# A change to a kernel

A Trainium2 kernel in Tile for eight cores. Each change is traced through the code before it is run; then its result is given, and at the end why.

## The inputs

From the reference program:

~~~python
D_MODEL = 1024
BATCH = 1
SEQ = 2048
DEPTH = 1
D_MIX = D_MODEL
D_A = D_MIX // 4
D_B = D_MIX // 4
D_C = D_MIX // 2
A_HEADS = 4
A_HEAD_DIM = D_A // A_HEADS
SGU_CHUNK = 128
CONV_WIDTH = 31
C_HEADS = 4
C_HEAD_DIM = D_C // C_HEADS
HGRN_CHUNK = 64
LN_EPS = 1e-5
DEEPNORM_ALPHA = (2 * DEPTH) ** 0.25
DEEPNORM_BETA = (8 * DEPTH) ** -0.25
SPLIT_SIZES = (D_A, D_A, D_A, D_B, D_B, D_B, D_C, D_C, D_C, D_C)
D_IN = 3 * D_A + 3 * D_B + 4 * D_C
kernel_name = "hybrid_sgu_conformer_hgrn2_deepnorm"
_first_inputs = setup_float32
_narrow_inputs = setup_float32
~~~

The reference program's inputs, by name, type and shape, before any split over the cores:

~~~text
x: bfloat16 [1, 2048, 1024]
w_in: bfloat16 [1, 1024, 3584]
sgu_ln_g: bfloat16 [1, 256]
sgu_ln_b: bfloat16 [1, 256]
sgu_w: bfloat16 [1, 4, 128, 128]
sgu_b: bfloat16 [1, 4, 128]
conv_w: bfloat16 [1, 31, 256]
conv_b: bfloat16 [1, 256]
conv_ln_g: bfloat16 [1, 256]
conv_ln_b: bfloat16 [1, 256]
hgrn_lb: bfloat16 [1, 512]
hgrn_norm_g: bfloat16 [1, 512]
w_out: bfloat16 [1, 1024, 1024]
post_ln_g: bfloat16 [1, 1024]
post_ln_b: bfloat16 [1, 1024]
~~~

## The kernel

This version passes the check below. Lines that stand in the diff are not repeated here, as marked.

~~~python
import ml_dtypes
import numpy as np
import concourse.bass as bass
import concourse.tile as tile
from concourse import mybir
from concourse.libnrt import PhysicalAddress, get_dma_mask_from_physical
from concourse.replica_groups import logical_to_physical_core_id
F32 = mybir.dt.float32
BF = mybir.dt.bfloat16
U8 = mybir.dt.uint8
AF = mybir.ActivationFunctionType
ALU = mybir.AluOpType
ET = mybir.EngineType
ALPHA = 2.0 ** 0.25
EPS = 1e-5
GROUPS = [list(range(8))]
LEVELS = [1, 2, 4, 8, 16]
SEND_GROUPS = [[1, 4, 5], [2, 3, 6, 7]]
def input_shard_spec():
    return {}
def _consts():
    eye = np.eye(128, dtype=np.float32)
    m32 = np.zeros((128, 32), np.float32)
    m32[np.arange(128), np.arange(128) % 32] = 1.0
    f = np.concatenate([eye, np.triu(np.ones((128, 128), np.float32)), m32], axis=1).astype(ml_dtypes.bfloat16)
    m = np.zeros((128, len(LEVELS), 64), np.uint8)
    for li, h in enumerate(LEVELS):
        ts = [t for t in range(128) if (t // h) % 2 == 1]
        for j, t in enumerate(ts):
            lo = (t // (2 * h)) * 2 * h
            m[lo:lo + h, li, j] = 1
    mb = m.reshape(128, -1).view(ml_dtypes.bfloat16)
    return np.ascontiguousarray(np.concatenate([f, mb], axis=1))
def _route_to_rank0(arm, rank):
    base = arm.logical - arm.logical % 8
    dst = logical_to_physical_core_id(base, arm.node_id_4)
    src = logical_to_physical_core_id(base + rank, arm.node_id_4)
    return dst, get_dma_mask_from_physical(src, dst)
def kernel(tc, ins, outs):
    nc = tc.nc
    out = outs[0]
    x, w_in, w_out = ins["x"], ins["w_in"], ins["w_out"]
    v, s, g, te = nc.vector, nc.scalar, nc.gpsimd, nc.tensor
    NCST = 288 + len(LEVELS) * 32
    const_d = nc.inline_tensor(_consts(), name="const_c")
    with (
        tc.tile_pool(name="cst", bufs=1) as cst,
        tc.tile_pool(name="wts", bufs=1) as wts,
        tc.tile_pool(name="act", bufs=1) as act,
        tc.tile_pool(name="lvl", bufs=2) as lvl,
        tc.tile_pool(name="mp", bufs=3) as mp,
        tc.tile_pool(name="dr", bufs=1, space=bass.MemoryType.DRAM) as dr,
        tc.tile_pool(name="pj", bufs=2, space=bass.MemoryType.PSUM) as pj,
        tc.tile_pool(name="ps", bufs=2, space=bass.MemoryType.PSUM) as ps,
        tc.tile_pool(name="pz", bufs=1, space=bass.MemoryType.PSUM) as pz,
    ):
        kon = cst.tile([128, NCST], BF, name="kon")
        nc.scalar.dma_start(out=kon[:], in_=const_d[:, :])
# ... lines 59 to 64 stand in the diff
        cwr = cst.tile([64, 128], BF, name="cwr")
        v.memset(cwr[:].bitcast(F32), 0.0)
        vec = cst.tile([10, 128], BF, name="vec")
        for gi in range(8):
            na = 4 if gi < 7 else 3
            if gi % 2 == 0:
                eng = g
            else:
                eng = nc.scalar
            eng.dma_start(out=cwr[8 * gi:8 * gi + 8, 0:32 * na].rearrange("b (a c) -> b a c", c=32),
                          in_=ins["conv_w"][0, 4 * gi:4 * gi + na, :].rearrange("a (b c) -> b a c", c=32))
        g.dma_start(out=vec[0:2, :], in_=ins["conv_b"].rearrange("o (c p) -> (o c) p", p=128))
        g.dma_start(out=vec[2:4, :], in_=ins["conv_ln_g"].rearrange("o (c p) -> (o c) p", p=128))
        g.dma_start(out=vec[4:6, :], in_=ins["conv_ln_b"].rearrange("o (c p) -> (o c) p", p=128))
        g.dma_start(out=vec[6:10, :], in_=ins["hgrn_norm_g"].rearrange("o (c p) -> (o c) p", p=128))
        pid = nc.sync.partition_id()
        xrows = x.rearrange("b s d -> (b s) d")
        nc.sync.dma_start(out=xn[:, 0, :], in_=xrows[bass.ds(pid * 256, 128), :])
        nc.sync.dma_start(out=xn[:, 1, :], in_=xrows[bass.ds(pid * 256 + 128, 128), :])
# ... lines 84 to 101 stand in the diff
        v.memset(mhalf[:], -0.5)
        sfx = act.tile([128, 4, 258], F32, name="sfx")
        v.memset(sfx[:, :, 256:258], 1.0)
        hb = act.tile([128, 2, 292], BF, name="hb")
        v.memset(hb[:, :, 288:292].bitcast(F32), 0.0)
        pre_s = act.tile([128, 8, 64], BF, name="pre_s")
        v.memset(pre_s[:, 0, :].bitcast(F32), 0.0)
        suf = act.tile([128, 4, 256], F32, name="suf")
# ... lines 110 to 115 stand in the diff
        qq = act.tile([128, 4, 256], BF, name="qq")
        V = act.tile([128, 2, 512], BF, name="V")
        P = act.tile([128, 8, 128], BF, name="P")
        P01 = act.tile([128, 4, 128], BF, name="P01")
        msg = act.tile([128, 8, 66], BF, name="msg")
        got = act.tile([128, 8, 66], BF, name="got")
        run = act.tile([128, 7, 64], F32, name="run")
        Sb = act.tile([128, 8, 64], BF, name="Sb")
        sg = act.tile([128, 2, 288], BF, name="sg")
        yT = act.tile([128, 8, 256], BF, name="yT")
        agT = act.tile([128, 2, 256], BF, name="agT")
        bgT = act.tile([128, 2, 256], BF, name="bgT")
        cgT = act.tile([128, 4, 256], BF, name="cgT")
        hs = act.tile([128, 8, 286], BF, name="hs")
        vg = act.tile([128, 2, 256], BF, name="vg")
        vn = act.tile([128, 2, 256], BF, name="vn")
        uT = act.tile([128, 2, 256], BF, name="uT")
        wT = cst.tile([128, 4, 128], BF, name="wT")
        vT = cst.tile([128, 10], F32, name="vT")
        vga = cst.tile([128, 4], F32, name="vga")
        cb = act.tile([128, 2, 256], BF, name="cb")
        cen = act.tile([128, 2, 256], BF, name="cen")
        every = [wts.tile([128, 7, 1024], BF, name=f"every{t}") for t in range(2)]
        own = pid == 0
        orow = out.rearrange("b (r t p) d -> p (b r) t d", r=8, t=2)
        hdr = dr.tile([256, 292], BF, name="hdr")
        def projT(name, b0, nb, off=32, n=256, pool=None, tag="pj"):
            p = (pool or pj).tile([128, nb, n], F32, tag=tag, name="p_" + name)
            for b in range(nb):
                for k in range(8):
                    te.matmul(p[:, b, :], lhsT=wg[name][:, k, (b0 + b) * 128:(b0 + b + 1) * 128],
                              rhs=xT[:, k, off:off + n], start=(k == 0), stop=(k == 7))
            return p
        def projN(name, t, lo, n):
            p = pj.tile([128, n], F32, tag="pj", name="pn_" + name)
            for k in range(8):
                te.matmul(p[:], lhsT=xT[:, k, 32 + t * 128:160 + t * 128], rhs=wg[name][:, k, lo:lo + n],
                          start=(k == 0), stop=(k == 7))
# ... lines 154 to 178 stand in the diff
                        for k in range(4):
                            kx = half * 4 + k
# ... lines 181 to 196 stand in the diff
                v.tensor_scalar(out=cwT[:], in0=pw[:], scalar1=0.5, scalar2=None, op0=ALU.mult)
# ... lines 198 to 211 stand in the diff
                for u in range(2):
                    v.tensor_copy(out=msg[:, u::2, 64:66].bitcast(F32), in_=sfx[:, :, 0:1])
# ... lines 214 to 220 stand in the diff
                def up(h):
                    bv, nb = views(h), 128 // h
                    M = mp.tile([128, 4, 256], BF, name="M")
                    Ms[h] = M
                    Mv, prev, sufv, qv, kv = bv(M), bv(pre), bv(suf), bv(qT), bv(kT)
                    if h == 1:
                        g.tensor_copy(out=Mv[:, :, :, 0, :], in_=kv[:, :, :, 0, :])
                        g.tensor_copy(out=sufv[:, :, :, 0, :], in_=prev[:, :, :, 1, :])
                    else:
                        g.tensor_tensor(out=Mv[:, :, :, 0, :], in0=kv[:, :, :, 0, :], in1=sufv[:, :, :, 0, :], op=ALU.mult)
                    v.tensor_tensor(out=Mv[:, :, :, 1, :], in0=qv[:, :, :, 1, :], in1=prev[:, :, :, 1, :], op=ALU.mult)
                    if h < 128:
                        Tv = T[h][:].rearrange("p n (b two) -> p n b two", two=2)
                        if h > 1:
                            g.tensor_tensor(out=sufv[:, :, :, 0, :], in0=sufv[:, :, :, 0, :],
                                            in1=Tv[:, :, :, 1].unsqueeze(3).broadcast_to([128, 4, nb, h]), op=ALU.mult)
                        v.tensor_tensor(out=prev[:, :, :, 1, :], in0=prev[:, :, :, 1, :],
                                        in1=Tv[:, :, :, 0].unsqueeze(3).broadcast_to([128, 4, nb, h]), op=ALU.mult)
                    else:
                        v.tensor_tensor(out=qq[:, :, 0:128], in0=qT[:, :, 0:128], in1=pre[:, :, 0:128], op=ALU.mult)
                def gram(h):
                    M = Ms[h]
                    if h < 32:
                        pm = ps.tile([128, 8, 64], F32, tag="ps", name="p_m")
                        for t in range(2):
                            for hd in range(4):
                                r = M[:, hd, t * 128:(t + 1) * 128].rearrange("p (b two h) -> p b two h", two=2, h=h)[:, :, 1, :]
                                te.matmul(pm[:, t * 4 + hd, :], lhsT=M[:, hd, t * 128:(t + 1) * 128], rhs=r, start=True, stop=True)
                    elif h < 128:
                        pm = ps.tile([128, 8, 64], F32, tag="ps", name="p_m")
                        for b in range(64 // h):
                            lo = 2 * h * b
                            for t in range(2):
                                for hd in range(4):
                                    te.matmul(pm[lo:lo + h, t * 4 + hd, 0:h], lhsT=M[:, hd, t * 128 + lo:t * 128 + lo + h],
                                              rhs=M[:, hd, t * 128 + lo + h:t * 128 + lo + 2 * h], start=True, stop=True, tile_position=(0, lo))
                    else:
                        pm = ps.tile([128, 4, 128], F32, tag="ps", name="p_m2")
                        for hd in range(4):
                            te.matmul(pm[:, hd, :], lhsT=M[:, hd, 0:128], rhs=M[:, hd, 128:256], start=True, stop=True)
                    pend[h] = pm
                def merge(h):
                    pm = pend[h]
                    if h < 32:
                        Pv = P[:].rearrange("p n (b two h) -> p n b two h", two=2, h=h)[:, :, :, 1, :]
                        mk = maskt[:, LEVELS.index(h), :].rearrange("p (b h) -> p b h", h=h).unsqueeze(1).broadcast_to([128, 8, 64 // h, h])
                        v.copy_predicated(out=Pv, mask=mk, data=pm[:].rearrange("p n (b h) -> p n b h", h=h))
                    elif h < 128:
                        for b in range(64 // h):
                            lo = 2 * h * b
                            s.copy(out=P[lo:lo + h, :, lo + h:lo + 2 * h], in_=pm[lo:lo + h, :, 0:h])
                    else:
                        s.copy(out=P01[:], in_=pm[:])
                        for hd in range(4):
                            s.activation(out=qq[:, hd, 128:256], in_=Ms[128][:, hd, 128:256], func=AF.Copy, scale=T[128][:, hd, 0:1])
                def diag(t):
                    pd = ps.tile([128, 4, 128], F32, tag="ps", name="p_d")
# ... lines 278 to 288 stand in the diff
                        te.transpose(pk[:, hd * 2 + t, :], kk[:, hd, t * 128:(t + 1) * 128], ident)
# ... lines 290 to 370 stand in the diff
                for t in range(2):
                    st = act.tile([128, 6], F32, name=f"st{t}")
                    v.bn_stats(out=st[:], in_=vg[:, t, :])
# ... lines 374 to 390 stand in the diff
                        for i in range(4):
                            cb_ = c * 4 + i
                            te.matmul(pc[32 * i:32 * i + 32, c, :], lhsT=wst[:, gi * 8 + cb_, :], rhs=hs[:, cb_, 2 + 4 * gi:258 + 4 * gi],
# ... lines 394 to 399 stand in the diff
                    for t in range(2):
                        for hh in range(2):
                            hd = pr * 2 + hh
                            te.matmul(pm[64 * hh:64 * hh + 64, t, :], lhsT=vn[:, t, hd * 64:(hd + 1) * 64], rhs=wT[:, hd, :], start=True, stop=True)
                    pms.append(pm)
                for pr in range(2):
                    tmp = lvl.tile([128, 2, 128], BF, name="tmpa")
                    v.tensor_tensor(out=tmp[:], in0=pms[pr][:], in1=bsb[:, pr, :].unsqueeze(1).broadcast_to([128, 2, 128]), op=ALU.add)
                    v.tensor_tensor(out=yT[:, pr, :], in0=tmp[:].rearrange("p t c -> p (t c)"), in1=agT[:, pr, :], op=ALU.mult)
# ... lines 409 to 438 stand in the diff
                    p = ps.tile([128, 4, 128], F32, tag="ps", name="p_o")
                    for hd in range(4):
                        vs = slice(hd * 128, (hd + 1) * 128)
                        te.matmul(p[:, hd, :], lhsT=V[:, 0, vs], rhs=(P01 if t else P)[:, hd, :], start=True, stop=False, skip_group_check=True)
                        if t:
                            te.matmul(p[:, hd, :], lhsT=V[:, 1, vs], rhs=P[:, 4 + hd, :], start=False, stop=False, skip_group_check=True)
                        te.matmul(p[:, hd, :], lhsT=Sv[:, hd, :], rhs=qq[:, hd, t * 128:(t + 1) * 128], start=False, stop=True, skip_group_check=True)
                    po[t] = p
                def o_rms(t):
                    cs = slice(t * 128, (t + 1) * 128)
                    osq = lvl.tile([128, 4, 128], BF, name="osq")
                    s.activation(out=osq[:], in_=po[t][:], func=AF.Square)
                    og = lvl.tile([128, 4, 128], BF, name="og")
                    for hd in range(4):
                        v.scalar_tensor_tensor(out=og[:, hd, :], in0=po[t][:, hd, :], scalar=vga[:, hd:hd + 1], in1=cgT[:, hd, cs], op0=ALU.mult, op1=ALU.mult)
                    pr_ = pj.tile([128, 4, 128], F32, tag="pj", name="p_r")
                    te.matmul(pr_[:], lhsT=one_n[:], rhs=osq[:], start=True, stop=True)
                    r = lvl.tile([128, 4, 128], BF, name="rr")
                    rl = lvl.tile([128, 4, 128], F32, name="rl")
                    s.activation(out=rl[:], in_=pr_[:], func=AF.Ln, bias=epsc[:])
                    s.activation(out=r[:], in_=rl[:], func=AF.Exp, scale=-0.5)
                    v.tensor_tensor(out=yT[:, 4:8, cs], in0=og[:], in1=r[:], op=ALU.mult)
                def z_mm(t, ks, first=False, last=False):
                    for n in range(2):
                        if first:
                            zp[t, n] = pz.tile([128, 512], F32, tag=f"z{t}{n}", name="p_z")
                        p = zp[t, n]
                        for k in ks:
                            te.matmul(p[:], lhsT=yT[:, k, t * 128:(t + 1) * 128], rhs=wo[:, k, n * 512:(n + 1) * 512],
                                      start=(first and k == ks[0]), stop=(last and k == ks[-1]), skip_group_check=True)
                        if first:
                            for b in range(4):
                                te.matmul(p[:, b * 128:(b + 1) * 128], lhsT=xT[:, n * 4 + b, 32 + t * 128:160 + t * 128], rhs=ident,
                                          start=False, stop=False, skip_group_check=True)
                fst = [act.tile([128, 2, 6], F32, name=f"fst{t}") for t in range(2)]
                fmv = [act.tile([128, 2], F32, name=f"fmv{t}") for t in range(2)]
                def stats(t):
                    st, mv = fst[t], fmv[t]
                    for n in range(2):
                        v.bn_stats(out=st[:, n, :], in_=zp[t, n][:])
                    v.bn_aggr(out=mv[:], in_=st[:].rearrange("p a b -> p (a b)"))
                    v.tensor_scalar(out=mv[:, 1:2], in0=mv[:, 1:2], scalar1=EPS / ALPHA ** 2, scalar2=None, op0=ALU.add)
                    g.tensor_tensor(out=mv[:, 1:2], in0=mv[:, 1:2], in1=mhalf[:, 0:1], op=ALU.pow)
                    v.tensor_scalar(out=mv[:, 0:1], in0=mv[:, 0:1], scalar1=mv[:, 1:2], scalar2=-1.0, op0=ALU.mult, op1=ALU.mult)
                def norm(t):
                    mv = fmv[t]
                    nb_ = act.tile([128, 1024], BF, name=f"nb{t}")
                    for n in range(2):
                        sl = slice(n * 512, (n + 1) * 512)
                        s.activation(out=nb_[:, sl], in_=zp[t, n][:], func=AF.Identity, scale=mv[:, 1:2], bias=mv[:, 0:1])
                        v.tensor_tensor(out=nb_[:, sl], in0=nb_[:, sl], in1=pg[:, sl], op=ALU.mult)
                        v.tensor_tensor(out=nb_[:, sl], in0=nb_[:, sl], in1=pb[:, sl], op=ALU.add)
# ... lines 491 to 505 stand in the diff
            for t in range(2):
                for arm in tc.SwitchCoreId([ET.Pool], n=256):
                    r_ = arm.logical % 8
                    if r_ == 0:
                        if t == 0:
                            cc.wait_entry_barrier(synchronizes=[e[:] for e in every])
                        for gi, grp in enumerate(SEND_GROUPS):
                            n = sum(bin(_route_to_rank0(arm, q)[1]).count("1") for q in grp)
                            cc.wait_inc(cc.sems[2 + 2 * t + gi], n, acquire=[every[t][:, q - 1, :] for q in grp])
                        continue
                    dst, mask = _route_to_rank0(arm, r_)
                    pa = PhysicalAddress.from_phys(dst, node_id=arm.node_id_4)
                    gi = 0 if r_ in SEND_GROUPS[0] else 1
                    cc.remote_dma(every[t][:, r_ - 1, :], nbs[t][:], remote_sem=cc.sems[2 + 2 * t + gi], pid=pa.pnc, routing_id=pa.rid, dma_engine_mask=mask)
        for t in range(2):
            nc.sync.dma_start(out=orow[:, 0, t, :], in_=nbs[t][:], cond=own)
            nc.sync.dma_start(out=orow[:, 1, t, :], in_=every[t][:, 0, :], cond=own)
            nc.sync.dma_start(out=orow[:, 4:6, t, :], in_=every[t][:, 3:5, :], cond=own)
            nc.sync.dma_start(out=orow[:, 2:4, t, :], in_=every[t][:, 1:3, :], cond=own)
            nc.sync.dma_start(out=orow[:, 6:8, t, :], in_=every[t][:, 5:7, :], cond=own)
~~~

## The check

Each version is built for the chip and then run in the instruction-level simulator with its race detector on. The run must end, and the outputs must be finite and agree with the reference within bounds. A version can fail by a data race, a semaphore race, a deadlock, NaN or inf, wrong values, a read of memory that it has not written, or a refusal by the build. The simulator fills memory that was never written with NaN and refuses most reads of bytes that still belong to an earlier tile. Tile gives a tile its slot at its first write; tiles of one tag take their slots in the order in which the code first writes them, while other ready work may be reordered; a deadlock over slots is found when the kernel is built. The race detector takes semaphore waits and drains, with what follows from them, as order. Queue order serves between TensorE's matmuls and transposes, except in the row-tile case below; on another engine it does not order a compute instruction's write after an earlier compute instruction's read, whatever the distance. It also counts as data races, when nothing orders them, two engines on one PSUM bank and 32-partition quadrant, reads included; two matmuls from different row tiles of one tiling mode into one bank and quadrant; and two Pool instructions in which different Q7 cores both read or both write the same 16 partitions, the cores being counted from each operand's start partition. A wait on an engine's compute instruction covers its earlier compute instructions. Most reads of SBUF or PSUM bytes last written under another tensor's name are refused, padding included.

## Change 1, to the kernel above

~~~diff
--- before.py
+++ after.py
@@ -59,6 +59,8 @@
         ident, caus, m32 = kon[:, 0:128], kon[:, 128:256], kon[:, 256:288]
         maskt = kon[:, 288:NCST].bitcast(U8).rearrange("p (l j) -> p l j", j=64)
         s.preload_act_table_set("sigmoid_and_others")
+        ones = cst.tile([128, 256], BF, name="ones")
+        v.memset(ones[:], 1.0)
         xn = act.tile([128, 2, 1024], BF, name="xn")
         xh = act.tile([32, 1024], BF, name="xh")
         v.memset(xh[:].bitcast(F32), 0.0)
@@ -84,18 +86,16 @@
         hoff = nc.sync.snap((pid + 7) % 8)
         wg = {}
         win = w_in.rearrange("o (k p) e -> p (o k) e", p=128)
-        def load_w(name, lo, n=512, parts=1):
+        def load_w(name, lo, n=512, parts=1, eng=nc.sync):
             t = wts.tile([128, 8, n], BF, name="w_" + name)
             m = n // parts
             for i in range(parts):
-                nc.sync.dma_start(out=t[:, :, i * m:(i + 1) * m], in_=win[:, :, lo + i * m:lo + (i + 1) * m])
+                eng.dma_start(out=t[:, :, i * m:(i + 1) * m], in_=win[:, :, lo + i * m:lo + (i + 1) * m])
             wg[name] = t
         one_n = cst.tile([128, 128], BF, name="one_n")
         v.memset(one_n[:], 1.0 / 128)
         one_c = cst.tile([128, 128], BF, name="one_c")
         v.memset(one_c[:], 1.0 / 256)
-        ones = cst.tile([128, 256], BF, name="ones")
-        v.memset(ones[:], 1.0)
         epsc = cst.tile([128, 1], F32, name="epsc")
         v.memset(epsc[:], EPS)
         mhalf = cst.tile([128, 2], F32, name="mhalf")
@@ -110,6 +110,7 @@
         g.memset(suf[:], 1.0)
         xT = act.tile([128, 8, 288], BF, name="xT")
         fT = act.tile([128, 4, 256], F32, name="fT")
+        pre = act.tile([128, 4, 256], BF, name="pre")
         kT = act.tile([128, 4, 256], BF, name="kT")
         qT = act.tile([128, 4, 256], BF, name="qT")
         kk = act.tile([128, 4, 256], BF, name="kk")
@@ -154,25 +155,16 @@
             return p
         with tc.collective(replica_groups=GROUPS, shared_outs=[got[:], Sb[:]] + [e[:] for e in every], sems=6) as cc:
             with tc.manual_schedule():
+                warm = pj.tile([128, 256], F32, tag="pj", name="p_warm")
+                for _ in range(24):
+                    te.matmul(warm[:], lhsT=ones[:, 0:128], rhs=ones[:], start=True, stop=True)
                 load_w("cf", 2048, parts=2)
                 nc.sync.dma_start(out=xh[:, :], in_=xrows[bass.ds(hoff * 256 + 224, 32), :], cond=(pid > 0))
                 load_w("cq", 1536, parts=2)
+                load_w("bv", 768, parts=2)
                 load_w("ci", 2560)
-                load_w("bv", 768)
                 load_w("auv", 0)
-                sw = cst.tile([128, 4, 128], BF, name="sw")
-                nc.sync.dma_start(out=sw[:], in_=ins["sgu_w"].rearrange("o h t s -> t (o h) s"))
-                lng = cst.tile([128, 256], BF, name="lng")
-                lnb = cst.tile([128, 256], BF, name="lnb")
-                nc.sync.dma_start(out=lng[:], in_=ins["sgu_ln_g"].broadcast_to([128, 256]))
-                nc.sync.dma_start(out=lnb[:], in_=ins["sgu_ln_b"].broadcast_to([128, 256]))
-                bsb = cst.tile([128, 2, 128], BF, name="bsb")
-                for h in range(4):
-                    nc.sync.dma_start(out=bsb[64 * (h % 2):64 * (h % 2) + 64, h // 2, :],
-                                      in_=ins["sgu_b"][0, h:h + 1, :].broadcast_to([64, 128]))
                 load_w("ag", 512, 256)
-                load_w("bg", 1280, 256)
-                load_w("cg", 3072)
                 for t in range(2):
                     for half in range(2):
                         p = pj.tile([128, 4, 128], BF, tag="pj", name="p_xt")
@@ -181,16 +173,18 @@
                             te.transpose(p[:, k, :], xn[:, t, kx * 128:(kx + 1) * 128], ident)
                         v.tensor_copy(out=xT[:, half * 4:half * 4 + 4, 32 + t * 128:160 + t * 128], in_=p[:])
                 T = {1: fT}
-                def f_half(hp):
-                    p = projT("cf", hp * 2, 2)
+                def f_proj(hp):
+                    return projT("cf", hp * 2, 2)
+                def f_half(hp, p):
                     h2 = slice(hp * 2, hp * 2 + 2)
                     s.activation(out=fT[:, h2, :], in_=p[:], func=AF.Sigmoid)
                     s.activation(out=kT[:, h2, :], in_=p[:], func=AF.Sigmoid, scale=-1.0)
+                    s.activation(out=pre[:, h2, :], in_=p[:], func=AF.Sigmoid)
                     for hd in range(hp * 2, hp * 2 + 2):
                         v.tensor_tensor_scan(out=sfx[:, hd, 0:256][:, ::-1], data0=fT[:, hd, ::-1], data1=ones[:],
                                              initial=1.0, op0=ALU.mult, op1=ALU.mult)
                     v.tensor_tensor(out=kk[:, h2, :], in0=kT[:, h2, :], in1=sfx[:, h2, 1:257], op=ALU.mult)
-                f_half(0)
+                p = f_proj(0)
                 pw = ps.tile([128, 64], BF, tag="ps", name="p_cw")
                 te.transpose(pw[:], cwr[:], ident[0:64, 0:64])
                 cwT = cst.tile([128, 64], BF, name="cwT")
@@ -198,14 +192,16 @@
                 wst = cst.tile([128, 64, 32], BF, name="wst")
                 g.tensor_tensor(out=wst[:], in0=m32.unsqueeze(1).broadcast_to([128, 64, 32]),
                                 in1=cwT[:].unsqueeze(2).broadcast_to([128, 64, 32]), op=ALU.mult)
-                f_half(1)
+                f_half(0, p)
+                p = f_proj(1)
+                f_half(1, p)
                 s.preload_act_table_set("silu_and_others")
                 p = ps.tile([128, 8, 32], BF, tag="ps", name="p_xt")
                 for k in range(8):
                     te.transpose(p[:, k, :], xh[:, k * 128:(k + 1) * 128], ident[0:32, 0:32])
                 v.tensor_copy(out=xT[:, :, 0:32], in_=p[:])
                 for l in range(1, 8):
-                    tl = act.tile([128, 4, 256 >> l], F32, name=f"T{l}")
+                    tl = act.tile([128, 4, 256 >> l], F32 if l == 7 else BF, name=f"T{l}")
                     pv_ = T[1 << (l - 1)][:].rearrange("p h (b two) -> p h b two", two=2)
                     v.tensor_tensor(out=tl[:], in0=pv_[:, :, :, 0], in1=pv_[:, :, :, 1], op=ALU.mult)
                     T[1 << l] = tl
@@ -214,7 +210,6 @@
                 for hp in range(2):
                     p = projT("cq", hp * 2, 2)
                     s.activation(out=qT[:, hp * 2:hp * 2 + 2, :], in_=p[:], func=AF.Silu)
-                pre = fT
                 Ms, pend = {}, {}
                 def views(h):
                     return lambda ap: ap[:].rearrange("p n (b two h) -> p n b two h", two=2, h=h)
@@ -278,11 +273,53 @@
                     for h in range(4):
                         te.matmul(pd[:, h, :], lhsT=kT[:, h, t * 128:(t + 1) * 128], rhs=qT[:, h, t * 128:(t + 1) * 128], start=True, stop=True)
                     v.tensor_tensor(out=P[:, t * 4:t * 4 + 4, :], in0=pd[:], in1=ident.unsqueeze(1).broadcast_to([128, 4, 128]), op=ALU.mult)
+                sgp = []
+                def glu(c):
+                    p = projT("bv", 2 + c, 1, off=0, n=288)
+                    s.activation(out=sg[:, c, :], in_=p[:, 0, :], func=AF.Tanh, scale=0.5)
+                def val(c):
+                    sgp.append(projT("bv", c, 1, off=0, n=288, pool=pz, tag=f"z0{c}"))
+                def hmul(c):
+                    v.scalar_tensor_tensor(out=hb[:, c, 0:288], in0=sg[:, c, :], scalar=1.0, in1=sgp[c][:, 0, :], op0=ALU.add, op1=ALU.mult)
+                def ci(t):
+                    p = projN("ci", t, 0, 512)
+                    s.copy(out=V[:, t, :], in_=p[:])
+                def vgate(t):
+                    p = projN("auv", t, 256, 256)
+                    s.activation(out=vg[:, t, :], in_=p[:], func=AF.Gelu_apprx_tanh)
+                glu(0)
                 up(1)
-                p = projN("ci", 0, 0, 512)
-                s.copy(out=V[:, 0, :], in_=p[:])
                 diag(0)
                 diag(1)
+                glu(1)
+                gram(1)
+                up(2)
+                merge(1)
+                val(0)
+                gram(2)
+                up(4)
+                merge(2)
+                val(1)
+                hmul(0)
+                gram(4)
+                up(8)
+                hmul(1)
+                merge(4)
+                load_w("bg", 1280, 256)
+                nc.sync.dma_start(out=hdr[:].rearrange("(c p) t -> p c t", p=128), in_=hb[:])
+                sw = cst.tile([128, 4, 128], BF, name="sw")
+                nc.sync.dma_start(out=sw[:], in_=ins["sgu_w"].rearrange("o h t s -> t (o h) s"))
+                lng = cst.tile([128, 256], BF, name="lng")
+                lnb = cst.tile([128, 256], BF, name="lnb")
+                nc.sync.dma_start(out=lng[:], in_=ins["sgu_ln_g"].broadcast_to([128, 256]))
+                nc.sync.dma_start(out=lnb[:], in_=ins["sgu_ln_b"].broadcast_to([128, 256]))
+                for a in range(4):
+                    nc.sync.dma_start(out=hs[32 * a:32 * a + 32, :, :], in_=hdr[:].rearrange("(b c) t -> c b t", c=32)[:, :, a:a + 286])
+                bsb = cst.tile([128, 2, 128], BF, name="bsb")
+                for h in range(4):
+                    nc.sync.dma_start(out=bsb[64 * (h % 2):64 * (h % 2) + 64, h // 2, :],
+                                      in_=ins["sgu_b"][0, h:h + 1, :].broadcast_to([64, 128]))
+                ci(0)
                 pk = pz.tile([128, 8, 128], BF, tag="z10", name="p_k")
                 for hd in range(4):
                     for t in range(2):
@@ -290,81 +327,40 @@
                 kn = act.tile([128, 8, 128], BF, name="kn")
                 s.copy(out=kn[:, 0:4, :], in_=pk[:, 0:4, :])
                 s.copy(out=kn[:, 4:8, :], in_=pk[:, 4:8, :])
-                p = projN("ci", 1, 0, 512)
-                s.copy(out=V[:, 1, :], in_=p[:])
-                gram(1)
-                up(2)
-                merge(1)
-                sgp = []
-                def glu(c):
-                    p = projT("bv", 2 + c, 1, off=0, n=288)
-                    s.activation(out=sg[:, c, :], in_=p[:, 0, :], func=AF.Tanh, scale=0.5)
-                def hmul(c):
-                    v.scalar_tensor_tensor(out=hb[:, c, 0:288], in0=sg[:, c, :], scalar=1.0, in1=sgp[c][:, 0, :], op0=ALU.add, op1=ALU.mult)
-                glu(0)
+                gram(8)
+                up(16)
+                merge(8)
+                ci(1)
+                s.preload_act_table_set("gelu_apprx_tanh_and_others")
+                gram(16)
+                up(32)
+                merge(16)
+                vgate(0)
                 pS = pz.tile([128, 4, 128], F32, tag="z11", name="p_S")
                 for hd in range(4):
                     for t in range(2):
                         te.matmul(pS[:, hd, :], lhsT=kn[:, hd * 2 + t, :], rhs=V[:, t, hd * 128:(hd + 1) * 128], start=(t == 0), stop=(t == 1))
                 s.copy(out=msg[:, :, 0:64], in_=pS[:].rearrange("p h (u v) -> p (h u) v", u=2))
-                gram(2)
-                up(4)
-                merge(2)
-                glu(1)
-                s.preload_act_table_set("gelu_apprx_tanh_and_others")
-                gram(4)
-                up(8)
-                merge(4)
-                sgp.append(projT("bv", 0, 1, off=0, n=288, pool=pz, tag="z00"))
-                up(16)
-                hmul(0)
-                gram(8)
-                sgp.append(projT("bv", 1, 1, off=0, n=288, pool=pz, tag="z01"))
-                inc = cc.remote_dma_broadcast_einops(got[:], msg[:], remote_sem=cc.sems[0], rearrange="R P S F -> S P R F")
-                cc.wait_inc(cc.sems[0], inc, acquire=[got[:]])
-                merge(8)
-                hmul(1)
-                nc.sync.dma_start(out=hdr[:].rearrange("(c p) t -> p c t", p=128), in_=hb[:])
-                wo = wts.tile([128, 8, 1024], BF, name="wo")
-                wor = w_out.rearrange("o (k p) e -> p (o k) e", p=128)
-                nc.sync.dma_start(out=wo[:, 0:4, :], in_=wor[:, 0:4, :])
-                for a in range(4):
-                    nc.sync.dma_start(out=hs[32 * a:32 * a + 32, :, :], in_=hdr[:].rearrange("(b c) t -> c b t", c=32)[:, :, a:a + 286])
-                nc.sync.dma_start(out=wo[:, 4:8, :], in_=wor[:, 4:8, :])
-                pg = cst.tile([128, 1024], BF, name="pg")
-                pb = cst.tile([128, 1024], BF, name="pb")
-                nc.sync.dma_start(out=pg[:], in_=ins["post_ln_g"].broadcast_to([128, 1024]))
-                nc.sync.dma_start(out=pb[:], in_=ins["post_ln_b"].broadcast_to([128, 1024]))
-                up(32)
-                p = projN("auv", 0, 256, 256)
-                s.activation(out=vg[:, 0, :], in_=p[:], func=AF.Gelu_apprx_tanh)
-                gram(16)
-                merge(16)
-                p = projN("auv", 1, 256, 256)
-                s.activation(out=vg[:, 1, :], in_=p[:], func=AF.Gelu_apprx_tanh)
                 gram(32)
                 merge(32)
                 up(64)
+                inc = cc.remote_dma_broadcast_einops(got[:], msg[:], remote_sem=cc.sems[0], rearrange="R P S F -> S P R F")
+                cc.wait_inc(cc.sems[0], inc, acquire=[got[:]])
+                load_w("cg", 3072, eng=g)
+                wo = wts.tile([128, 8, 1024], BF, name="wo")
+                wor = w_out.rearrange("o (k p) e -> p (o k) e", p=128)
+                g.dma_start(out=wo[:, 0:4, :], in_=wor[:, 0:4, :])
+                vgate(1)
+                gram(64)
+                merge(64)
+                up(128)
+                pv = pz.tile([128, 10], BF, tag="z10", name="p_v")
+                te.transpose(pv[:], vec[:], ident[0:10, 0:10])
+                v.tensor_copy(out=vT[:], in_=pv[:])
+                v.tensor_scalar(out=vga[:], in0=vT[:, 6:10], scalar1=1.0 / ALPHA, scalar2=None, op0=ALU.mult)
                 p = projT("auv", 0, 2)
                 s.activation(out=uT[:], in_=p[:], func=AF.Gelu_apprx_tanh)
                 s.preload_act_table_set("silu_and_others")
-                up(128)
-                gram(64)
-                merge(64)
-                pv = pz.tile([128, 10], BF, tag="z10", name="p_v")
-                te.transpose(pv[:], vec[:], ident[0:10, 0:10])
-                pw = pz.tile([128, 4, 128], BF, tag="z11", name="p_w")
-                for h in range(4):
-                    te.transpose(pw[:, h, :], sw[:, h, :], ident)
-                v.tensor_copy(out=run[:, 0, :], in_=got[:, 0, 0:64])
-                for j in range(1, 7):
-                    v.scalar_tensor_tensor(out=run[:, j, :], in0=run[:, j - 1, :], scalar=got[:, j, 64:66].bitcast(F32),
-                                           in1=got[:, j, 0:64], op0=ALU.mult, op1=ALU.add)
-                v.tensor_copy(out=pre_s[:, 1:8, :], in_=run[:])
-                inc = cc.remote_dma_broadcast_einops(Sb[:], pre_s[:], remote_sem=cc.sems[1], rearrange="R P S F -> S P R F")
-                cc.wait_inc(cc.sems[1], inc, acquire=[Sb[:]])
-                p = projT("ag", 0, 2)
-                s.activation(out=agT[:], in_=p[:], func=AF.Silu)
                 gram(128)
                 merge(128)
                 mva = act.tile([128, 2, 2], F32, name="mva")
@@ -374,17 +370,23 @@
                     v.bn_aggr(out=mva[:, t, :], in_=st[:])
                 v.tensor_scalar(out=mva[:, :, 1], in0=mva[:, :, 1], scalar1=EPS, scalar2=None, op0=ALU.add)
                 g.tensor_tensor(out=mva[:, :, 1], in0=mva[:, :, 1], in1=mhalf[:], op=ALU.pow)
-                v.tensor_copy(out=vT[:], in_=pv[:])
-                v.tensor_scalar(out=vga[:], in0=vT[:, 6:10], scalar1=1.0 / ALPHA, scalar2=None, op0=ALU.mult)
-                v.scalar_tensor_tensor(out=wT[:], in0=pw[:], scalar=1.0 / ALPHA, in1=caus.unsqueeze(1).broadcast_to([128, 4, 128]), op0=ALU.mult, op1=ALU.mult)
-                v.tensor_scalar(out=bsb[:], in0=bsb[:], scalar1=1.0 / ALPHA, scalar2=None, op0=ALU.mult)
+                g.tensor_copy(out=run[:, 0, :], in_=got[:, 0, 0:64])
+                for j in range(1, 7):
+                    g.scalar_tensor_tensor(out=run[:, j, :], in0=run[:, j - 1, :], scalar=got[:, j, 64:66].bitcast(F32),
+                                           in1=got[:, j, 0:64], op0=ALU.mult, op1=ALU.add)
+                g.tensor_copy(out=pre_s[:, 1:8, :], in_=run[:])
+                inc = cc.remote_dma_broadcast_einops(Sb[:], pre_s[:], remote_sem=cc.sems[1], rearrange="R P S F -> S P R F")
+                cc.wait_inc(cc.sems[1], inc, acquire=[Sb[:]])
+                g.dma_start(out=wo[:, 4:8, :], in_=wor[:, 4:8, :])
+                pg = cst.tile([128, 1024], BF, name="pg")
+                pb = cst.tile([128, 1024], BF, name="pb")
+                g.dma_start(out=pg[:], in_=ins["post_ln_g"].broadcast_to([128, 1024]))
+                g.dma_start(out=pb[:], in_=ins["post_ln_b"].broadcast_to([128, 1024]))
                 for t in range(2):
                     v.tensor_scalar(out=vn[:, t, :], in0=vg[:, t, :], scalar1=mva[:, t, 0:1], scalar2=mva[:, t, 1:2], op0=ALU.subtract, op1=ALU.mult)
                 v.tensor_tensor(out=vn[:], in0=vn[:], in1=lng[:].unsqueeze(1).broadcast_to([128, 2, 256]), op=ALU.mult)
                 v.tensor_tensor(out=vn[:], in0=vn[:], in1=lnb[:].unsqueeze(1).broadcast_to([128, 2, 256]), op=ALU.add)
-                p = projT("bg", 0, 2)
-                s.activation(out=bgT[:], in_=p[:], func=AF.Silu)
-                v.tensor_tensor(out=agT[:], in0=agT[:], in1=uT[:], op=ALU.mult)
+                v.tensor_scalar(out=bsb[:], in0=bsb[:], scalar1=1.0 / ALPHA, scalar2=None, op0=ALU.mult)
                 pc = pz.tile([128, 2, 256], F32, tag="z11", name="p_c")
                 for c in range(2):
                     for gi in range(8):
@@ -394,6 +396,29 @@
                                       start=(gi == 0), stop=(gi == 7), tile_position=(0, 32 * i))
                 for c in range(2):
                     s.activation(out=cb[:, c, :], in_=pc[:, c, :], func=AF.Identity, bias=vT[:, c:c + 1])
+                pw = pz.tile([128, 4, 128], BF, tag="z10", name="p_w")
+                for h in range(4):
+                    te.transpose(pw[:, h, :], sw[:, h, :], ident)
+                v.scalar_tensor_tensor(out=wT[:], in0=pw[:], scalar=1.0 / ALPHA, in1=caus.unsqueeze(1).broadcast_to([128, 4, 128]), op0=ALU.mult, op1=ALU.mult)
+                pag = projT("ag", 0, 2)
+                s.activation(out=agT[:], in_=pag[:], func=AF.Silu)
+                g.tensor_tensor(out=agT[:], in0=agT[:], in1=uT[:], op=ALU.mult)
+                pm = pz.tile([128, 256], F32, tag="z00", name="p_mean")
+                for c in range(2):
+                    te.matmul(pm[:], lhsT=one_c[:], rhs=cb[:, c, :], start=(c == 0), stop=(c == 1))
+                v.tensor_tensor(out=cen[:], in0=cb[:], in1=pm[:].unsqueeze(1).broadcast_to([128, 2, 256]), op=ALU.subtract)
+                csq = act.tile([128, 2, 256], BF, name="csq")
+                s.activation(out=csq[:], in_=cen[:], func=AF.Square)
+                p = projT("bg", 0, 2)
+                s.activation(out=bgT[:], in_=p[:], func=AF.Silu)
+                pvr = pz.tile([128, 2], F32, tag="z01", name="p_var")
+                for t in range(2):
+                    for c in range(2):
+                        te.matmul(pvr[:, t:t + 1], lhsT=csq[:, c, t * 128:(t + 1) * 128], rhs=one_c[:, 0:1], start=(c == 0), stop=(c == 1))
+                bve = act.tile([128, 2], F32, name="bve")
+                brs = act.tile([128, 2], BF, name="brs")
+                v.tensor_scalar(out=bve[:], in0=pvr[:], scalar1=EPS, scalar2=None, op0=ALU.add)
+                g.tensor_tensor(out=brs[:], in0=bve[:], in1=mhalf[:], op=ALU.pow)
                 pms = []
                 for pr in range(2):
                     pm = ps.tile([128, 2, 128], F32, tag="ps", name="p_mx")
@@ -409,30 +434,16 @@
                 def cgate(hp):
                     p = projT("cg", hp * 2, 2)
                     s.activation(out=cgT[:, hp * 2:hp * 2 + 2, :], in_=p[:], func=AF.Silu)
-                pm = pj.tile([128, 256], F32, tag="pj", name="p_mean")
-                for c in range(2):
-                    te.matmul(pm[:], lhsT=one_c[:], rhs=cb[:, c, :], start=(c == 0), stop=(c == 1))
-                v.tensor_tensor(out=cen[:], in0=cb[:], in1=pm[:].unsqueeze(1).broadcast_to([128, 2, 256]), op=ALU.subtract)
-                csq = act.tile([128, 2, 256], BF, name="csq")
-                s.activation(out=csq[:], in_=cen[:], func=AF.Square)
                 cgate(0)
-                pvr = pz.tile([128, 2], F32, tag="z10", name="p_var")
-                for t in range(2):
-                    for c in range(2):
-                        te.matmul(pvr[:, t:t + 1], lhsT=csq[:, c, t * 128:(t + 1) * 128], rhs=one_c[:, 0:1], start=(c == 0), stop=(c == 1))
-                bve = act.tile([128, 2], F32, name="bve")
-                brs = act.tile([128, 2], BF, name="brs")
-                v.tensor_scalar(out=bve[:], in0=pvr[:], scalar1=EPS, scalar2=None, op0=ALU.add)
-                g.tensor_tensor(out=brs[:], in0=bve[:], in1=mhalf[:], op=ALU.pow)
-                cgate(1)
                 prb = pz.tile([128, 256], F32, tag="z10", name="p_rb")
                 for t in range(2):
                     te.matmul(prb[:, t * 128:(t + 1) * 128], lhsT=brs[:, t:t + 1].broadcast_to([128, 128]), rhs=ident, start=True, stop=True)
                 v.tensor_tensor(out=cen[:], in0=cen[:], in1=prb[:].unsqueeze(1).broadcast_to([128, 2, 256]), op=ALU.mult)
                 for c in range(2):
                     s.activation(out=cb[:, c, :], in_=cen[:, c, :], func=AF.Silu, scale=vT[:, 2 + c:3 + c], bias=vT[:, 4 + c:5 + c])
+                v.scalar_tensor_tensor(out=yT[:, 2:4, :], in0=bgT[:], scalar=1.0 / ALPHA, in1=cb[:], op0=ALU.mult, op1=ALU.mult)
+                cgate(1)
                 s.preload_act_table_set("natural_log_exp_and_others")
-                v.scalar_tensor_tensor(out=yT[:, 2:4, :], in0=bgT[:], scalar=1.0 / ALPHA, in1=cb[:], op0=ALU.mult, op1=ALU.mult)
                 Sv = Sb[:].rearrange("p (h u) v -> p h (u v)", u=2)
                 po, rr, zp, nbs = {}, {}, {}, {}
                 def o_mm(t):
@@ -491,15 +502,14 @@
                     nbs[t] = nb_
                 o_mm(0)
                 o_mm(1)
-                z_mm(0, [0, 1], first=True)
+                z_mm(0, [0, 1, 2, 3], first=True)
                 o_rms(0)
-                z_mm(0, [2, 3])
+                z_mm(1, [0, 1], first=True)
                 o_rms(1)
                 z_mm(0, [4, 5, 6, 7], last=True)
-                z_mm(1, [0, 1], first=True)
+                z_mm(1, [2, 3])
                 stats(0)
                 norm(0)
-                z_mm(1, [2, 3])
                 z_mm(1, [4, 5, 6, 7], last=True)
                 stats(1)
                 norm(1)
~~~

### Trace

1. Hunks in order.
- `ones` is created and memset earlier.
- `load_w` gains `eng`; a BF tile `pre` is added.
- 24 warm matmuls write one `pj` tile. The `bv` load is split in two. The `sw`, `lng`, `lnb`, `bsb`, `bg` and `cg` loads move later.
- `f_half` is split into `f_proj` and `f_half`, with a third Sigmoid into `pre`.
- T2..T64 become BF; T128 stays F32. `pre = fT` goes.
- glu, val, hmul, ci and vgate become helpers, and the level order changes. `pk`, `pS`, `p_v`, `p_w`, `p_mean` and `p_var` move among the `pz` tags.
- The `run` chain and the `agT` product move to Pool, as do the `cg`, `wo`, `pg` and `pb` loads.
- `z_mm` is reordered.

2. Warm-up. `v.memset(ones[:], 1.0)` precedes `te.matmul(warm[:], lhsT=ones[:, 0:128], rhs=ones[:]...)`. Output is 256 F32 = 1024 bytes, inside one bank, and K and M are 128. All 24 write with start=True on one engine, and nothing reads the tile, so its release depends only on the matmuls. The scan also reads `ones`, under the same name.

3. `pj` ring, 2 slots: warm, four `p_xt`, f0, f1, cq0, cq1, glu0, glu1, ci0, ci1, vgate0, vgate1, uT, pag, bg, cgate0, cgate1, then `p_r` twice. Could holding `p = f_proj(0)` across the `p_cw` work block the ring? `p_cw` takes `ps`, not `pj`. The ACT reads in `f_half(0, p)` precede `f_proj(1)`, and `p` is not rebound between, since the intervening lines assign `pw`, `cwT` and `wst`. cq0, the next user of f0's slot, comes after those reads. Each later tile is evacuated by the line following its matmuls.

4. `ps` ring, 2 slots: p_cw, p_xt, diag0, diag1, gram1, gram2, up to gram128, then p_mx twice and p_o twice. diag0 and diag1 are read in `diag`. For gram1 (diag0's slot) and gram2 (diag1's), the reads are issued earlier. gram4 takes gram1's slot, and `merge(1)` stands before `gram(2)`. gram8 needs merge(2), issued before val(1). gram16 needs merge(4), issued before `load_w("bg"...)`. gram32 follows merge(16); gram128 follows merge(64). No slot request precedes its release.

5. `mp` ring, 3 slots. up(8) reuses M1, whose readers in gram(1) are earlier. up(16) reuses M2 after gram(2), up(32) M4 after gram(4), up(64) M8 after gram(8), up(128) M16 after gram(16). `merge(128)` reads M128, never recycled.

6. `pz` tags, one slot each.
- z00: val(0), p_mean, zp[0,0]. hmul(0) reads the first and `cen` subtracts the second before the third is written.
- z01: val(1), p_var, zp[0,1]. hmul(1) and `bve` read in time.
- z10: pk, p_v, p_w, p_rb, zp[1,0]. Their readers are the kn copies, `vT`, `wT` and the `cen` product, each before its successor.
- z11: pS, p_c, zp[1,1]. The readers are the `msg` copy and the `cb` activations.

pk is 8·128·2 = 2048 bytes, one bank exactly. Every bank handover is visible as tile accesses, and Tile generates the semaphores.

7. Separating `pre` from `fT`. Who writes `pre` before `up(1)` reads it? `s.activation(out=pre[:, h2, :], ...)` for hp 0 and 1 covers all four heads. `T = {1: fT}`, and the T loop reads fT before any `up`; now fT is never altered. In up(1), Pool copies odd `prev` into `suf`, then Vector multiplies odd `prev` in place: a write after a read on another engine, tracked through the same tile. sfx, msg columns 64:66 and T128's `scale` stay F32. That pointer is the one operand that would have changed kind, and `F32 if l == 7` keeps it.

8. Precision. `pre` and T2..T64 now round to bf16 at each level: at most seven products at relative error about 2^-9, about 1.4 percent worst and typically well under one. M, qq and P were bf16 already, and the output is normalised around the residual x. A failure on value bounds looks unlikely, though the bound is not printed.

9. Pool queue. After up(64): broadcast of msg, wait on sems[0], cg and wo loads, up(128), mva pow, run chain, broadcast of pre_s, wait on sems[1], wo second half, pg, pb, agT product, brs pow. Can the first wait need something queued behind it? msg needs pS (kn, V) and sfx; kk, V and kn come from ACT, PE and Vector; no later Pool work feeds them. The second needs run, computed from `got`. All eight cores run this order, so neither wait forms a cycle. PE's gram(128) needs Pool's M128, queued behind the first wait only, and nothing before that wait needs gram(128).

10. Pool operands. `g.scalar_tensor_tensor(out=run[:, j, :], in0=run[:, j - 1, :], scalar=got[:, j, 64:66].bitcast(F32), in1=got[:, j, 0:64]...)`: all SBUF. The slice offset 64·2 + 132j bytes is a multiple of 4, so the F32 view is aligned. Does the chain have read-after-write cover? The Trainium skill's GPSIMD page says consecutive Pool instructions do not synchronise the Q7 cores, but each core owns its 16 partitions; every operand starts at partition 0, and Tile tracks the dependency too. Whether this instruction form is accepted on Pool the Trainium skill does not say; this is residual build risk. The `agT` product is a plain SBUF tensor_tensor.

11. Moved loads. `bg` is loaded before projT("bg"); `cg` before cgate(0); `sw` before the p_w transposes; `lng`, `lnb` before the vn products; `bsb` before its scaling, and the scaled tile is read in the `tmpa` loop; `wo` halves before z_mm of their k ranges; pg, pb before norm. hs comes from hdr, itself from hb after both hmul calls. Column reads end at 3 + 286 = 289, below 292, and columns 288:292 are memset.

12. Names: `vT` is written before `cb` uses its bias and `vga` before o_rms; `wT` is written before the p_mx matmuls; `agT` is multiplied by uT before `yT`.

13. z order. `z_mm(0, [0,1,2,3], first=True)`: start at k=0, residuals start=False, then [4..7] ends with stop. For t=1: [0,1] first, [2,3], [4..7] last. Each zp has its own bank, so no start clears another group. yT 0:4 is written before, 4:8 by o_rms(t) before each last pass.

14. Space: `pre` adds 2048 bytes per partition; T2..T64 save 2·4·(128+64+32+16+8+4) = 2016. Net growth is negligible.

15. No step leads to a fault. The riskiest new access is the Pool `run` chain reading `got`; `cc.wait_inc(cc.sems[0], inc, acquire=[got[:]])` closes its ordering, leaving engine legality and bf16 decay products as modest doubts. The forecast is a pass.

Verdict before the run: it passes the check (chance of passing: 82 in 100).

### Result

The version was refused by the build.

~~~text
ValueError: I-679: Engine Pool is invalid for TensorScalarPtr instruction. Must be DVE. A scalar_tensor_tensor runs only on the Vector engine (DVE), and the compiler refuses the program. Use nc.vector.scalar_tensor_tensor
~~~

## Trying a fix

Step 10 of the trace left open whether Pool accepts this instruction form; the message settles it. It refuses `TensorScalarPtr` on Engine Pool, the form that `scalar_tensor_tensor` takes. The change moved the `run` chain from `v` to `g`, so each `j` in `range(1, 7)` asks Pool for that instruction, six in all. The copies around it are plain `tensor_copy`. No other printed `g` line uses `scalar_tensor_tensor`: the rest are copies, memsets, `tensor_tensor` and DMAs. The repair must compute `run[j-1] * decay + got[j]` in a form that Pool takes. Sending the line back to `v` would also build, but it would undo the move. Two `g.tensor_tensor` instructions, a product with the decay broadcast over 64 columns and then a sum, keep the chain on Pool.

~~~diff
--- before.py
+++ after.py
@@ -373,6 +373,7 @@
                 g.tensor_copy(out=run[:, 0, :], in_=got[:, 0, 0:64])
                 for j in range(1, 7):
-                    g.scalar_tensor_tensor(out=run[:, j, :], in0=run[:, j - 1, :], scalar=got[:, j, 64:66].bitcast(F32),
-                                           in1=got[:, j, 0:64], op0=ALU.mult, op1=ALU.add)
+                    g.tensor_tensor(out=run[:, j, :], in0=run[:, j - 1, :],
+                                    in1=got[:, j, 64:66].bitcast(F32).broadcast_to([128, 64]), op=ALU.mult)
+                    g.tensor_tensor(out=run[:, j, :], in0=run[:, j, :], in1=got[:, j, 0:64], op=ALU.add)
                 g.tensor_copy(out=pre_s[:, 1:8, :], in_=run[:])
                 inc = cc.remote_dma_broadcast_einops(Sb[:], pre_s[:], remote_sem=cc.sems[1], rearrange="R P S F -> S P R F")
~~~

Pool already runs `tensor_tensor` with a broadcast input, mixed F32 and BF operands and an in-place output in `up`, so the form should build. The product stays F32 in `run`, all operands start at partition 0, and the sum rewrites the same 64 columns, which Tile tracks. No tile is added. The remaining risk is a fault that the refusal hid, such as a race around the moved loads or the bf16 decay values; it weighs modestly. Chance of passing: 83 in 100.

The patched version passed the check.

The run confirms that the build accepts the Pool chain as two `g.tensor_tensor` calls and that the values, races and slots pass the check; the patched version was not run on a chip. The patch cures the fault. It gives up the fused form: twelve arithmetic instructions instead of six. The other place to mend is the engine prefix, `v` in place of `g`, which no run tested here and which gives up the move to Pool.

## Why change 1 failed

The deciding rule comes from the message: this instruction form is allowed on Vector only, wherever its operands lie. Before the change the prefix chain was issued on `v`, and that engine prefix was its only protection. The SBUF operands, the aligned F32 view and the tracked dependencies do not bear on the refusal.

On a chip. The build refuses this version, so no program exists and nothing reaches a chip.

The trace in hindsight. Step 10 went wrong. It quoted the exact call and checked memory, alignment and core ownership, but left acceptance of the form on Pool as residual build risk. Step 15 then weighed it as modest. No printed line puts `scalar_tensor_tensor` on Pool except the changed one; all others are `v.`, while `g.` carries `tensor_tensor`, `tensor_copy` and `memset`. That pattern was a warning, not proof.

Step 9 is also false in its mechanism. It treated each `cc.wait_inc` as holding the Pool queue and called M128 "queued behind the first wait". By default the call only declares a count; the later accesses to `got` or `Sb` wait. `up(128)` touches neither, so it is not held by it. The no-cycle conclusion stands.

Step 8 puts the worst case too low. It counts seven roundings, but T4 to T64 are products of T tiles that are already rounded, so their errors accumulate and enter `pre` as well. The 1.4 percent is therefore no bound; the patched version keeps the same bf16 tiles and passes, so the conclusion on values stands.

Step 1 misdescribes some moves. `pk`, `pS` and `p_v` keep their tags; `p_w` goes from z11 to z10, `p_var` from z10 to z01, and `p_mean` comes from `pj`. `glu` and `hmul` were helpers already.

To carry over. When a change moves an instruction from Vector to Pool, check that the instruction form itself is allowed on Pool, as well as its operands: here `scalar_tensor_tensor` is accepted only on Vector, while `tensor_tensor` is accepted on Pool.
